# A change to a kernel

A Trainium2 kernel in raw Bass. Each change is traced through the code before it is run; then its result is given, and at the end why.

## The inputs

From the reference program:

~~~python
D_MODEL = 1024
BATCH = 1
SEQ = 512
DEPTH = 1
D_MIX = D_MODEL
D_CONF = D_MIX // 4
D_ATT = D_MIX // 4
D_SC = D_MIX // 4
D_POOL = D_MIX - D_CONF - D_ATT - D_SC
HEAD_DIM = 64
N_ATT_HEADS = D_ATT // HEAD_DIM
CONF_KERNEL = 31
SC_KERNEL = 3
POOL_WINDOWS = (2, 4, 8, 16)
N_POOL_GROUPS = len(POOL_WINDOWS)
POOL_GROUP_DIM = D_POOL // N_POOL_GROUPS
D_FF = 4 * D_MODEL
D_PLE = 256
Q_BLOCK = 128
EPS = 1e-6
SPLITS = (2 * D_CONF, D_ATT, D_ATT, D_ATT, N_ATT_HEADS, D_SC, D_SC, D_SC, D_POOL)
D_IN = sum(SPLITS)
SPLIT_IDX = tuple(int(s) for s in np.cumsum(SPLITS)[:-1])
HQ_A = 8
HKV_A = 2
DH_A = 64
WINDOW = 128
BLOCK_A = 128
H_B = 4
DK_B = 128
DV_B = 256
GK_RANK = 16
GATE_NORMALIZER = 16.0
CHUNK_B = 64
SUB_B = 16
D_FF_2 = 2816
CONV_W = 3
QA_W = HQ_A * DH_A
KVA_W = HKV_A * DH_A
QKB_W = H_B * DK_B
VB_W = H_B * DV_B
SPLITS_2 = (QA_W, KVA_W, KVA_W, QKB_W, QKB_W, VB_W, VB_W, GK_RANK, D_MODEL, D_MODEL)
_drawn_inputs = setup_inputs
def setup_inputs(seed=0):
    out = dict(first_inputs(seed))
    for name, value in second_inputs(seed + 1).items():
        if name != "x":
            out[name + "_2"] = value
    return out
def setup_inputs(seed=0):
    import zlib
    import numpy as np
    out = dict(_drawn_inputs(seed))
    spreads = {}
    factors = {'b_forget': 8.0,
     'conf_ln_g': 3.285,
     'conf_ln_b': 8.0,
     'pool_scale': 2.877,
     'g_ple_pre': 5.432,
     'ln_mix_g_2': 3.074,
     'q_norm_g_2': 8.0,
     'k_norm_g_2': 8.0,
     'sinks_2': 200.0,
     'b_gk_2': 7.726,
     'gla_norm_g_2': 7.176,
     'ln_ffn_g_2': 2.71,
     'conv_b_2': 8.0}
    for name, (base, spread) in spreads.items():
        noise = np.random.default_rng([zlib.crc32(name.encode()), seed]).standard_normal(out[name].shape)
        drawn = base * np.exp(spread * noise) if base else spread * noise
        out[name] = jnp.asarray(drawn.astype(out[name].dtype))
    for name, factor in factors.items():
        out[name] = (out[name] * factor).astype(out[name].dtype)
    return out
~~~

## The kernel

This version passes the check below. Parts that the changes do not touch are left out, as marked.

~~~python
import concourse.bass as bass
from concourse import mybir
from contextlib import ExitStack
import numpy as np
F32 = mybir.dt.float32
F32R = mybir.dt.float32r
I32 = mybir.dt.int32
U32 = mybir.dt.uint32
ACT = mybir.ActivationFunctionType
ALU = mybir.AluOpType
AX = mybir.AxisListType
T = 512
# ... lines 13 to 121 left out
        self.before = before
# ... lines 123 to 132 left out
class Order:
    def __init__(self, sections=()):
        self.found = []
        self.cut = set()
# ... lines 137 to 186 left out
    def say(self, *step):
        self.steps.append(step)
# ... lines 189 to 229 left out
        before = max((q for q in self.pair_units if q < c), default=None)
# ... lines 231 to 250 left out
    def block(self, tile, spec, x, first, last, rows=128):
        self.say("mm", tile, self.weight(spec), x, first, last, rows)
        self.tick()
    def tile(self, specs, xs):
        t = self.ring()
        for j, (spec, x) in enumerate(zip(specs, xs)):
            self.block(t, spec, x, j == 0, j == len(specs) - 1)
        return t
    def pair(self, s, first, second, f, post):
# ... lines 260 to 262 left out
        for spec in (first, second):
# ... lines 264 to 267 left out
        p.before = self.in_stage.get(s)
# ... lines 269 to 387 left out
    def paced(self, *steps):
        def take():
            for step in steps:
                step()
                yield 1
        g = take()
        next(g)
        self.beside(g)
# ... lines 396 to 404 left out
    def head(self, s, ready, specs, mid):
        x = "A" + s
# ... lines 407 to 491 left out
    def head_halves(self, s, post, specs, mid):
        sums, spread, make, pending, when, place = post
        x = "A" + s
# ... lines 495 to 574 left out
    def mixer1(self, ready):
        fm = lambda c0: column("w_in", c0)
        A = [("A1", j) for j in range(8)]
# ... lines 578 to 603 left out
        t = self.tile(fm(128), A)
# ... lines 605 to 607 left out
        def pool(j):
            t = self.tile(fm(1284 + 768 + 128 * j), A)
# ... lines 610 to 613 left out
        for j in range(2):
            for what, c0 in (("sc_c", 512), ("sc_h", 0), ("sc_b", 256)):
                t = self.tile(fm(1284 + c0 + 128 * j), A)
# ... lines 617 to 724 left out
    def mlp1(self, post):
        A = [("A2", j) for j in range(8)]
        fu = lambda f: column("w_up", 128 * f)
# ... lines 728 to 730 left out
        out = self.head_halves("2", post, [fu(f) for f in range(6)], self.wide(fu(6), "A2"))
        self.paced(*(lambda f=f: up(f, out[f]) for f in range(7)))
        for f in range(7, 10):
            if f == 8:
                self.beside(self.forms("2"))
            t = self.tile(fu(f), A)
# ... lines 737 to 747 left out
        def down(g, first, pairs_at):
            taken = 0
            f0, f1 = DOWN[g]
            for m in range(8):
                t = self.ring()
                for f in range(f0, f1):
                    if taken in pairs_at:
# ... lines 755 to 758 left out
                        q = first + 2 * pairs_at.index(taken)
                        self.pair("2", fu(q), fu(q + 1), q, post)
# ... lines 761 to 766 left out
            if taken in pairs_at:
                q = first + 2 * pairs_at.index(taken)
                self.pair("2", fu(q), fu(q + 1), q, post)
# ... lines 770 to 776 left out
        self.paced(lambda: None, lambda: None, lambda: None, lambda: self.say("ple_in"))
# ... lines 778 to 801 left out
        def parts_of(a, *ms):
            first = a not in sums_in
            if first:
                sums_in[a] = self.bank(4)
            self.say("sum_parts", "p3", sums_in[a], a, ms, first, 7 in ms)
# ... lines 807 to 834 left out
    def mixer2(self, post):
        name = "w_in_2"
        A = [("A4", j) for j in range(8)]
# ... lines 838 to 859 left out
        for h in range(4):
            t = self.tile(fm(at("kb", 128 * h)), A)
# ... lines 862 to 871 left out
        for h in range(4):
            t = self.tile(fm(at("qb", 128 * h)), A)
# ... lines 874 to 880 left out
        for m in range(8):
            if m == 4:
                self.finish(lambda: self.moved)
            t = self.tile(fm(at("rb", 128 * m)), A)
# ... lines 885 to 892 left out
        def gate_a(m):
            t = self.tile(fm(at("ga", 128 * m)), A)
# ... lines 895 to 907 left out
        def gate(m):
            t = self.tile(fm(at("gb", 128 * m)), A)
# ... lines 910 to 1002 left out
                self.say("lv_ref", lv + 1)
                yield 1
            n = 2 if lv == 1 else 1
            for k in range(n):
                got = [self.ring(), self.ring()]
                self.say("lv_mm", lv, k, got)
                yield 1
                for q in range(2):
                    self.say("lv_put", lv, 2 * k + q, got[q])
                    self.close(got[q])
                if lv < 6 and k == 0:
                    yield 1
                    self.say("lv_exp", lv + 1)
                yield (2 if lv < 6 else 3) if k == n - 1 else 1
        self.say("st_ref")
        yield 3
        for hh in range(4):
            t = self.ring()
            self.say("diag_mm", hh, t)
            if hh == 0:
                self.say("st_scale0")
            yield 1
            self.say("diag_put", hh, t)
            self.close(t)
            yield 1
        self.say("st_scale1")
        yield 3
        for n in range(3):
            t = self.ring()
            self.say("st_turn", n, t)
            self.close(t)
            if n == 2:
                self.moved = True
            yield 3
            for q in range(2):
                t = self.ring()
                self.say("st_mm", n, q, t)
                self.close(t)
            yield 3
        for hh in range(4):
            for eh in range(2):
                t = self.ring()
                self.say("gla_out", hh, eh, t)
                self.close(t)
                self.yb += 1
            yield 2
        while self.ya < 4:
            yield 2
        t = self.bank(6)
        for hh in range(6):
            if hh < 4:
                self.say("gn_square", hh)
                yield 3
            if hh > 1:
                self.say("gn_sum", hh - 2, t)
        self.say("gn_rsqrt", t)
        yield 6
        for hh in range(4):
            while self.silu < 2 * hh + 2:
                yield 1
            b = self.bank(4 + hh % 2)
            self.say("gn_spread", hh, b)
            yield 2
            for eh in range(2):
                self.say("gn_out", hh, eh, b)
                if 2 * hh + eh >= 2:
                    self.say("gn_lo", 2 * hh + eh - 2)
            self.gated = hh == 3
            yield 2
        self.say("gn_lo", 6)
        self.say("gn_lo", 7)
    def mlp2(self, ready):
        A = [("A5", j) for j in range(8)]
        fa = lambda f: column("w_ffn_in_2", 128 * f)
        fu = lambda f: column("w_ffn_in_2", 2816 + 128 * f)
        self.say("clear4")
        out = self.head("5", ready, [fa(0), fa(1), fu(0), fu(1), fa(2), fu(2)], self.wide(fa(3), "A5"))
        def first(f, t):
            self.say("ffn_a", f, t)
            self.close(t)
# ... lines 1083 to 1094 stand in the diff
            if f > 5:
                self.paced(lambda: None, lambda: self.say("ffn_split", f))
        def post(p):
            f = p.f
            self.say("ffn_first", p)
            self.say("ffn_second", p)
            self.close(p.x)
            yield 1
            self.say("ffn_tap", f)
            yield 2
            self.say("ffn_taps", f)
            yield 3
            self.say("ffn_silu", f)
            yield 1
            self.say("ffn_mul", f)
            yield 2 if f == 21 else 10
            self.say("ffn_split", f)
        def pair(f):
            self.pair("5", fa(f), fu(f), f, post)
        def down(n):
            fs = range(*DOWN2[n])
            for m in range(8):
                t = self.ring()
                if n == 3:
                    self.say("y_base", m)
                for f in fs:
                    self.block(t, block("w_ffn_out_2", 128 * f, 128 * m), ("F2", f), f == fs[0], f == fs[-1])
                    if f == fs[-1]:
                        self.say("down2", m, t, n)
                        self.close(t)
                    if len(self.plan) % CH == 0:
                        yield
        def chunks(g, n):
            for _ in range(n):
                next(g)
        for f in range(4, 8):
            if f == 5:
                self.beside(self.forms("5", 4))
            plain(f)
        self.align()
        d0, d1, d2 = (down(n) for n in range(3))
        chunks(d0, 1)
        self.say("t_split", "5", 4)
        chunks(d0, 1)
        self.finish()
        self.banks = (0, 1, 2, 3, 6, 7)
        for f in range(8, 22):
            pair(f)
            chunks(d0 if f < 10 else d1 if f < 16 else d2, 1)
        self.finish()
        for _ in down(3):
            pass
class Memory:
    def __init__(self, nc, dram, psum):
        self.nc = nc
        self.dram = dram
        self.bank = psum
        self.top = 1152
        f = self.fixed
        self.H = f("H", [128, 8, T])
        self.AH = f("AH", [128, 8, T], F32R)
        self.AL = f("AL", [128, 8, T], F32R)
        self.WR = f("WR", [128, NRAW, CH * 128])
        self.WH = f("WH", [128, NW, CH * 128], F32R)
        self.WL = f("WL", [128, NW, CH * 128], F32R)
        self.C = f("C", [128, N_CONST])
        self.PM = f("PM", [128, N_PARAM])
        self.GKU = f("GKU", [80, 512])
        self.NR = f("NR", [128, 416])
        self.base = self.top
        at = self.at
        self.RBC1 = at("RBC1", 0, [128, T])
        self.BH = at("BH", 2, [128, 8, T], F32R)
        self.BL = at("BL", 18, [128, 8, T], F32R)
        self.UP = at("UP", 34, [128, 2, 30 + T])
        self.ST1 = at("ST1", 38.25, [128, 64])
        self.ACC = at("ACC", 38.5, [128, 2, T])
        self.RSQ = at("RSQ", 40.5, [128, T])
        self.SG = at("SG", 42.5, [128, 2, T])
        self.QA1 = at("QAUG", 46.5, [66, 4, T])
# ... lines 1175 to 1282 left out
    def x(self, kind, j):
        h, l = {"A": (self.AH, self.AL), "B1": (self.BH, self.BL), "D1": (self.DH, self.DL), "C1": (self.CHh, self.CLl),
                "F1": (self.FH1, self.FL1), "P1": (self.PH, self.PL), "Y2": (self.YAH, self.YAL),
                "Z2": (self.YBH, self.YBL), "M2": (self.MGH, self.MGL), "F2": (self.FH2, self.FL2)}[
                    "A" if kind[0] == "A" else kind]
# ... lines 1288 to 1379 left out
        b, before = order.raw[c], order.raw_before[c]
# ... lines 1381 to 1410 left out
def tensor_program(e, w, order, at, m):
    ident, one = m.c("ident"), m.c("one")
    first = [True]
# ... lines 1414 to 1577 left out
    def sums(n, t, direct, a):
        AC = m.sq(n)[1]
        if first[0]:
            first[0] = False
# ... lines 1582 to 1600 left out
    def sum_parts(n, t, a, ms, first, last):
        P = m.bank[t.bank]
        if first:
            free(t)
        for i in ms:
# ... lines 1606 to 1609 left out
            for q in (2 * a, 2 * a + 1):
                ins = e.matmul(P[:, q:q + 1], m.square(n, i)[:, 128 * q:128 * q + 128], one,
                               start=first and i == ms[0] and q == 2 * a, stop=last and i == ms[-1], skip_group_check=True)
# ... lines 1613 to 1824 left out
def scalar_program(e, w, order, at, m):
# ... lines 1826 to 1872 left out
    def x_hi(s, i, a=None):
# ... lines 1874 to 1876 left out
        e.activation(m.AH[:, i, cols(a)], m.H[:, i, cols(a)], ACT.Copy, scale=m.p(GAIN[s], i)).then_inc(
            *at.up("x_hi", "x_hi", "A" + s, i, parts(a)[0]))
        at.both(a, "x_hi", "A" + s, i)
# ... lines 1880 to 2046 left out
    def ya(j, t):
        w.wait_ge(*at("full", t.id))
        e.activation(m.YA[:, j, :], m.bank[t.bank][:], ACT.Copy).then_inc(*at.up("ya", "ya", j))
        at.also(("ya", j), "read", t.id)
    def lv_exp(lv):
        x = flat(m.EX) if lv < 6 else flat(m.EX)[:, 0:1024]
        w.wait_ge(*at("lv_refq", lv))
        if lv < 6:
            w.wait_ge(*at("lv_refk", lv))
        e.activation(x, x, ACT.Exp, scale=1.0 / 16).then_inc(*at.up("lv_exp", "lv_exp", lv))
    def st_ref():
        w.wait_ge(*at("lv_mm", 5))
        e.activation(flat(m.KT), flat(m.BC), ACT.Exp, scale=1.0 / 16).then_inc(*at.up("st_exp", "st_exp"))
        w.wait_ge(*at("decay3", 3))
        e.activation(m.NR[:, 400:416], halves(flat(m.BC), 128)[:, :, 127], ACT.Exp, scale=1.0 / 16).then_inc(
            *at.up("st_exp", "st_decay"))
    def st_scale0():
        x = flat(m.EX)
        w.wait_ge(*at("st_ref"))
        e.activation(x, x, ACT.Exp, scale=1.0 / 16).then_inc(*at.up("st_exp", "st_kexp"))
    def st_turn(n, t):
        w.wait_ge(*at("full", t.id))
        if n >= 2:
            w.wait_ge(*at("st_mm", n - 2, 1))
        w.wait_ge(*at("st_decay"))
        w.wait_ge(*at("st_q"))
        e.activation(m.BC[:, n % 2, :], m.bank[t.bank][:], ACT.Copy).then_inc(*at.up("st_kd", "st_kd", n))
        at.also(("st_kd", n), "read", t.id)
    def gla_out(hh, eh, t):
        w.wait_ge(*at("full", t.id))
        w.wait_ge(*at("st_k"))
        w.wait_ge(*at("st_q"))
        e.activation(m.G1[:, 2 * hh + eh, :], m.bank[t.bank][:], ACT.Copy).then_inc(*at.up("yb", "yb", 2 * hh + eh))
        at.also(("yb", 2 * hh + eh), "read", t.id)
    def gn_square(hh):
        w.wait_ge(*at("qk_sums", 4))
        for eh in range(2):
            w.wait_ge(*at("yb", 2 * hh + eh))
            e.activation(m.gn_squares(hh)[:, eh, :], m.G1[:, 2 * hh + eh, :], ACT.Square).then_inc(
                *at.up("gn_square", "gn_square", hh, eh))
    def gn_out(hh, eh, t):
        i = 2 * hh + eh
        w.wait_ge(*at("gn_gated", i))
        e.activation(m.YBH[:, i, :], m.G1[:, i, :], ACT.Copy).then_inc(*at.up("x_hi", "x_hi", "Z2", i))
    def vb(q, n, t):
        if n % 2 == 0:
            w.wait_ge(*at("full", t.id))
        w.wait_ge(*at("roots", "4"))
        e.activation(m.VB[:, n, 256 * q:256 * q + 256], m.bank[t.bank][:, 256 * (n % 2):256 * (n % 2) + 256], ACT.Copy,
                     scale=m.roots("4", 4)[1][:, n:n + 1]).then_inc(*at.up("vb", "vb", q, n))
        if n % 2 == 1:
            at.also(("vb", q, n), "read", t.id)
    def rb_silu(i):
        x = m.rs(i)
        w.wait_ge(*at("rb", i))
        e.activation(x, x, ACT.Silu).then_inc(*at.up("rb_silu", "rb_silu", i))
    def ya_split(j):
        w.wait_ge(*at("ya", 3))
        e.activation(m.YAH[:, j, :], m.YA[:, j, :], ACT.Copy).then_inc(*at.up("x_hi", "x_hi", "Y2", j))
    def gate_a(i, t):
        g = m.GA[:, i % 2, :]
        w.wait_ge(*at("gate_a", i))
        e.activation(g, g, ACT.Sigmoid).then_inc(*at.up("gate_sig", "ga_sig", i))
    def gate_b(i, t):
        g = m.GB[:, i % 4, :]
        w.wait_ge(*at("gate_b", i))
        e.activation(g, g, ACT.Sigmoid).then_inc(*at.up("gate_sig", "gb_sig", i))
    def branch_b(i, t):
        w.wait_ge(*at("merged", i))
        e.activation(m.x("M2", i)[0], m.GB[:, i % 4, :], ACT.Copy).then_inc(*at.up("x_hi", "x_hi", "M2", i))
    def ffn_tap(f):
        s = f % 2
        w.wait_ge(*at("ffn_a", f))
        if f >= 2:
            w.wait_ge(*at("ffn_u", f - 2))
        e.activation(m.SS4[:, s, :], m.AP4[:, s, 2:2 + T], ACT.Identity, scale=m.p("conv_w", 3 * f + 2),
                     bias=m.p("conv_b", f)).then_inc(*at.up("ffn_tap", "ffn_tap", f))
    def ffn_silu(f):
        c = m.SS4[:, f % 2, :]
        w.wait_ge(*at("ffn_conv", f))
# ... lines 2127 to 2133 stand in the diff
        e.activation(m.GG4[:, p.f % 2, cols(0)], m.bank[p.x.bank][:, cols(0)], ACT.Copy).then_inc(
            *at.up("snap", "snap", p.id, 4))
        at.also(("snap", p.id, 4), "read", p.x.id)
    def ffn_split(f):
        w.wait_ge(*at("ffn_u", f))
        if f >= FS2:
            n = next(n for n, (a, b) in enumerate(DOWN2) if a <= f - FS2 < b)
            w.wait_ge(*at("down2", n, 7))
        e.activation(m.FH2[:, f % FS2, :], m.GG4[:, f % 2, :], ACT.Copy).then_inc(*at.up("x_hi", "x_hi", "F2", f))
    def ffn_u(f, t):
        if f < 6:
            ffn_split(f)
    run = {"s_snap": s_snap, "up_second": up_second, "t_u": t_u, "t_split": t_split, "up_split": up_split,
           "ffn_tap": ffn_tap, "ffn_silu": ffn_silu, "ffn_second": ffn_second, "ffn_split": ffn_split,
           "load_first": load_first, "w_hi0": w_hi0, "w_hi": w_hi, "x_hi": x_hi, "square": square, "v1": v1, "forget1": forget1, "forget2": forget2, "exp1": exp1, "scale1": scale1,
           "turned1": turned1, "split1": split1, "glu_gate": glu_gate, "ln_square": ln_square, "ln_out": ln_out,
           "pool_hi": pool_hi, "sc_h": sc_h, "sc_b": sc_b, "mix1": mix1, "ple_in": ple_in, "up1": up1, "ple_proj": ple_proj,
           "ple_gate": ple_gate, "gk_weights": gk_weights, "gk_low": gk_low, "va_turn": va_turn, "decay1": decay1, "qk_square": qk_square, "qk_rows": qk_rows,
           "exp2": exp2, "scale2": scale2, "turn2": turn2, "ya": ya, "lv_exp": lv_exp,
           "st_ref": st_ref, "st_scale0": st_scale0, "st_turn": st_turn, "gla_out": gla_out, "gn_square": gn_square,
           "gn_out": gn_out, "vb": vb, "rb_silu": rb_silu, "ya_split": ya_split, "gate_a": gate_a, "gate_b": gate_b,
           "branch_b": branch_b, "ffn_a": ffn_a, "ffn_u": ffn_u}
    for name, *a in order.steps:
        if name in run:
            run[name](*a)
def vector_program(e, w, order, at, m):
    def w_lo0(p):
        s = (slice(0, FIRST), slice(FIRST, CH * 128))[p]
        w.wait_ge(*at("w_hi0", p))
        e.tensor_tensor(m.WL[:, 0, s], m.WR[:, 0, s], m.WH[:, 0, s].bitcast(F32), ALU.subtract).then_inc(
            *at.up("w_lo", "w_lo0", p))
    def w_lo(k):
        kind, c = order.units[k]
        H, L = m.WH[:, k % NW, :].bitcast(F32), m.WL[:, k % NW, :]
        w.wait_ge(*at("w_hi", k))
        if k >= NW:
            w.wait_ge(*at("w_used", k - NW))
        if kind == 3:
            e.tensor_tensor(L[:, 0:512], m.raw(order.raw[c])[:, 512:1024], H[:, 0:512], ALU.subtract).then_inc(
                *at.up("w_lo", "w_lo", k))
        else:
            e.tensor_tensor(L, w_source(m, order, k), H, ALU.subtract).then_inc(*at.up("w_lo", "w_lo", k))
    def s_add(c, j):
        s = dict(order.found)[c]
        x, y, z = m.raw(order.raw[c]), m.raw(order.raw[c + 1]), m.ws(s)
        a11, a12, a21, a22, s1, s2 = x[:, 0:512], x[:, 512:1024], y[:, 0:512], y[:, 512:1024], z[:, 0, :], z[:, 1, :]
        if j == 1:
            w.wait_ge(*at("w_raw", c + 1))
            w.wait_ge(*at("rbc", s))
            if order.units_before(c) is not None:
                w.wait_ge(*at("w_lo", order.units_before(c)))
        elif j < 4:
            w.wait_ge(*at("w_raw", c))
            w.wait_ge(*at("s_add", c, 1))
        else:
            w.wait_ge(*at("s_add", c, 2))
            w.wait_ge(*at("w_lo", order.pair_units[c][0]))
        o, p, q, how = ((s1, a21, a22, ALU.add), (s2, a11, s1, ALU.subtract), (a21, a21, a11, ALU.subtract),
                        (a12, a12, s2, ALU.add))[j - 1]
        e.tensor_tensor(o, p, q, how).then_inc(*at.up("s_add", "s_add", c, j))
    def s_c22(p):
        x = m.snap(p, 3)
        w.wait_ge(*at("snap", p.id, 7))
        if p.s == "5":
            w.wait_ge(*at("x_lo", "F2", p.f - 2))
        e.tensor_tensor(m.GG4[:, p.f % 2, cols(1)] if p.s == "5" else x, x, m.snap(p, 2), ALU.add).then_inc(
            *at.up("s_c22", "s_c22", p.id))
    def s_c11(p, _):
        x = m.snap(p, 0)
        w.wait_ge(*at("s_full", p.id, 2))
        w.wait_ge(*at("snap", p.id, 1))
        e.tensor_tensor(x, x, m.bank[p.y.bank][:, cols(0)], ALU.add).then_inc(*at.up("s_c", "s_c11", p.id))
        at.also(("s_c11", p.id), "read", p.y.id)
    def s_c12(p, _):
        x = m.snap(p, 1)
        w.wait_ge(*at("s_full", p.id, 3))
        w.wait_ge(*at("snap", p.id, 6))
        e.tensor_tensor(x, x, m.bank[p.z.bank][:, cols(0)], ALU.add).then_inc(*at.up("s_c", "s_c12", p.id))
        at.also(("s_c12", p.id), "read", p.z.id)
    def t_2(s):
# ... lines 2214 to 2246 left out
    def x_lo(s, i, a=None):
        for b in parts(a):
            w.wait_ge(*at("x_hi", "A" + s, i, b))
        k = cols(a)
        e.scalar_tensor_tensor(m.AL[:, i, k], m.H[:, i, k], m.p(GAIN[s], i), m.AH[:, i, k].bitcast(F32), ALU.mult,
                               ALU.subtract).then_inc(*at.up("x_lo", "x_lo", "A" + s, i, parts(a)[0]))
        at.both(a, "x_lo", "A" + s, i)
# ... lines 2254 to 2640 left out
    def lv_put(lv, q, t):
# ... lines 2642 to 2644 left out
        if lv == 1:
            w.wait_ge(*at("at_clear"))
            A = m.AT[:, q, :].rearrange("p (n c i) -> p n c i", n=4, i=32)
            B = P[:].rearrange("p (n c i) -> p n c i", n=4, i=32)
            e.tensor_copy(A[0:64, :, 2:4, :], B[0:64, :, 0:2, :]).then_inc(*at.up("lv_put", "lv_put", lv, q, 0))
            e.tensor_copy(A[0:32, :, 1, :], B[64:96, :, 2, :]).then_inc(*at.up("lv_put", "lv_put", lv, q, 1))
            e.tensor_copy(A[64:96, :, 3, :], B[96:128, :, 3, :]).then_inc(*at.up("lv_put", "lv_put", lv, q))
# ... lines 2652 to 2680 left out
            hh = 2 * q + hd
            s = slice(256 * hh, 256 * hh + 256)
            ps = m.bank[t.bank][:, 256 * hd:256 * hd + 256]
            if n == 0:
                w.wait_ge(*at("lv_mm", 6))
                e.tensor_copy(m.ST2[:, 0, s], ps).then_inc(*at.up("state", "state", n, hh))
            else:
                w.wait_ge(*at("state", n - 1, hh))
                w.wait_ge(*at("st_decay"))
                e.scalar_tensor_tensor(m.ST2[:, n, s], m.ST2[:, n - 1, s], m.NR[:, 400 + 4 * hh + n:401 + 4 * hh + n], ps,
                                       ALU.mult, ALU.add).then_inc(*at.up("state", "state", n, hh))
        at.also(("state", n, 2 * q + 1), "read", t.id)
    def gn_rsqrt(t):
        w.wait_ge(*at("full", t.id))
        rsqrt("gn", m.bank[t.bank][:, 0:16], 16, 1.0 / 256)
        at.also(("root0", "gn"), "read", t.id)
    def gn_out(hh, eh, t):
        y = m.G1[:, 2 * hh + eh, :]
        w.wait_ge(*at("full", t.id))
        w.wait_ge(*at("gn_sum", 3))
        e.scalar_tensor_tensor(y, y, m.p("gla_g", eh), m.bank[t.bank][:], ALU.mult, ALU.mult).then_inc(
            *at.up("gn_normed", "gn_normed", 2 * hh + eh))
        if eh == 1:
            at.also(("gn_normed", 2 * hh + 1), "read", t.id)
    def gn_lo(i):
        low("Z2", i, m.G1[:, i, :])
    def rb(i, t):
        if i >= 4:
            w.wait_ge(*at("st_turn", 2))
        scaled(m.rs(i), t, "4").then_inc(*at.up("rb", "rb", i))
        at.also(("rb", i), "read", t.id)
    def ya_split(j):
        low("Y2", j, m.YA[:, j, :])
    def gate_a(i, t):
        if i >= 2:
            w.wait_ge(*at("branch_a", i - 2))
        else:
            w.wait_ge(*at("ya", 3))
        scaled(m.GA[:, i % 2, :], t, "4").then_inc(*at.up("gate_a", "gate_a", i))
        at.also(("gate_a", i), "read", t.id)
    def branch_a(i, t):
        w.wait_ge(*at("full", t.id))
        w.wait_ge(*at("ga_sig", i))
        w.wait_ge(*at("yb", 7))
        if i >= 4:
            w.wait_ge(*at("gn_gated", 7))
        e.tensor_tensor(m.MG[:, i, :], m.bank[t.bank][:], m.GA[:, i % 2, :], ALU.mult).then_inc(
            *at.up("branch_a", "branch_a", i))
        at.also(("branch_a", i), "read", t.id)
    def gate_b(i, t):
        if i >= 4:
            w.wait_ge(*at("x_lo", "M2", i - 4))
        else:
            w.wait_ge(*at("yb", 7))
        scaled(m.GB[:, i % 4, :], t, "4").then_inc(*at.up("gate_b", "gate_b", i))
        at.also(("gate_b", i), "read", t.id)
    def branch_b(i, t):
        g = m.GB[:, i % 4, :]
        w.wait_ge(*at("full", t.id))
        w.wait_ge(*at("gb_sig", i))
        e.tensor_tensor(g, m.bank[t.bank][:], g, ALU.mult).then_inc(*at.up("branch_b", "branch_b", i))
        at.also(("branch_b", i), "read", t.id)
        w.wait_ge(*at("branch_b", i))
        w.wait_ge(*at("branch_a", i))
        e.tensor_tensor(g, g, m.MG[:, i, :], ALU.add).then_inc(*at.up("branch_b", "merged", i))
        low("M2", i, g)
    def mix2(i, t):
        h = m.H[:, i, :]
        w.wait_ge(*at("full", t.id))
        e.tensor_tensor(h, h, m.bank[t.bank][:], ALU.add).then_inc(*at.up("h", "h", "5", i, 0))
        at.both(None, "h", "5", i)
        at.also(("h", "5", i), "read", t.id)
    def ffn_a(f, t):
        s = f % 2
        a, c = m.AP4[:, s, :], m.SS4[:, s, :]
        w.wait_ge(*at("full", t.id))
        w.wait_ge(*at("rbc", "5"))
        if f >= 2:
            w.wait_ge(*at("ffn_conv", f - 2))
        else:
# ... lines 2761 to 2767 stand in the diff
        w.wait_ge(*at("s_c12", p.id))
        w.wait_ge(*at("ffn_conv", f - 2))
        e.tensor_tensor(m.AP4[:, f % 2, 2:2 + T], m.snap(p, 0, 2), m.RBC4[:], ALU.mult).then_inc(
            *at.up("ffn_a", "ffn_a", f))
        at.also(("ffn_a", f), "sn_free", p.id)
    def ffn_mul(f):
        g = m.GG4[:, f % 2, :]
        p = order.pair_of[f]
        w.wait_ge(*at("snap", p, 4))
        w.wait_ge(*at("s_c22", p))
        w.wait_ge(*at("ffn_silu", f))
        e.tensor_tensor(g, g, m.SS4[:, f % 2, :], ALU.mult).then_inc(*at.up("ffn_u", "ffn_u", f))
    def ffn_taps(f):
        s = f % 2
        a, c = m.AP4[:, s, :], m.SS4[:, s, :]
        w.wait_ge(*at("ffn_tap", f))
        e.scalar_tensor_tensor(c, a[:, 1:1 + T], m.p("conv_w", 3 * f + 1), c, ALU.mult, ALU.add).then_inc(
            *at.up("ffn_conv", "ffn_mid", f))
        w.wait_ge(*at("ffn_mid", f))
        e.scalar_tensor_tensor(c, a[:, 0:T], m.p("conv_w", 3 * f), c, ALU.mult, ALU.add).then_inc(
            *at.up("ffn_conv", "ffn_conv", f))
    def ffn_u(f, t):
        g = m.GG4[:, f % 2, :]
        w.wait_ge(*at("full", t.id))
        w.wait_ge(*at("ffn_silu", f))
        if f >= 2:
            w.wait_ge(*at("x_lo", "F2", f - 2))
        e.tensor_tensor(g, m.bank[t.bank][:], m.SS4[:, f % 2, :], ALU.mult).then_inc(*at.up("ffn_u", "ffn_u", f))
        at.also(("ffn_u", f), "read", t.id)
        if 0 < f < 6:
            ffn_split(f - 1)
        if f == 5:
            ffn_split(f)
    def ffn_split(f):
        low("F2", f, m.GG4[:, f % 2, :])
    def down2(i, t, n):
        y, o = m.Y4[:, i, :], m.OT4[:, i % 2, :]
        P = m.bank[t.bank][:]
        w.wait_ge(*at("full", t.id))
        at.also(("full", t.id), "down2", n, i)
        if n == 0:
            e.tensor_copy(y, P).then_inc(*at.up("y4", "y4", 0, i))
            at.also(("y4", 0, i), "read", t.id)
        elif n < 3:
            w.wait_ge(*at("y4", n - 1, i))
            e.tensor_tensor(y, y, P, ALU.add).then_inc(*at.up("y4", "y4", n, i))
            at.also(("y4", n, i), "read", t.id)
        else:
            e.tensor_tensor(o, P, m.RBC4[:], ALU.mult).then_inc(*at.up("y4", "y4_last", i))
            at.also(("y4_last", i), "read", t.id)
            w.wait_ge(*at("y4_last", i))
            w.wait_ge(*at("y4_base", i))
            e.tensor_tensor(y, y, o, ALU.add).then_inc(*at.up("y4", "y4", 3, i))
    def y_base(i):
        y = m.Y4[:, i, :]
        w.wait_ge(*at("y4", 2, i))
        e.tensor_tensor(y, y, m.RBC4[:], ALU.mult).then_inc(*at.up("y4", "y4_scaled", i))
        w.wait_ge(*at("y4_scaled", i))
        e.tensor_tensor(y, y, m.H[:, i, :], ALU.add).then_inc(*at.up("y4", "y4_base", i))
    run = {"s_add": s_add, "s_c22": s_c22, "ffn_first": ffn_first, "ffn_mul": ffn_mul, "ffn_taps": ffn_taps, "ffn_split": ffn_split, "s_c11": s_c11, "s_c12": s_c12, "t_2": t_2, "t_3": t_3, "t_4": t_4, "t_split": t_split, "up_split": up_split,
           "up_second": up_second, "up_first": up_first, "w_lo0": w_lo0, "w_lo": w_lo, "x_lo": x_lo, "rsqrt_norm": rsqrt_norm, "rbc": rbc, "residual": residual, "qk1": qk1,
           "forget_in": forget_in, "forget0": forget0, "forget2": forget2, "mask1": mask1, "scale1": scale1,
           "split1": split1, "glu_gate": glu_gate, "glu": glu, "dwconv": dwconv, "ln_mean": ln_mean,
           "ln_center": ln_center, "ln_var": ln_var, "ln_out": ln_out, "pool_in": pool_in,
           "pool_lo": pool_lo, "sc_c": sc_c, "sc_h": sc_h, "sc_taps": sc_taps, "sc_b": sc_b, "mix1": mix1, "ple_in": ple_in, "up1": up1,
           "down1": down1, "ple_gate": ple_gate, "ple_gated": ple_gated, "ple_sum": ple_sum, "qk2": qk2, "gk_rest": gk_rest, "gk_low": gk_low, "gk_split": gk_split, "va_in": va_in,
           "gk_up": gk_up, "decay0": decay0, "decay2": decay2, "decay3": decay3, "kb": kb, "qb": qb,
           "qk_rsqrt": qk_rsqrt, "qk_norm": qk_norm, "sinks": sinks, "mask2": mask2, "scale2": scale2, "lv_ref": lv_ref,
           "lv_scale": lv_scale, "lv_put": lv_put, "st_ref": st_ref, "st_scale1": st_scale1, "diag_put": diag_put,
           "st_mm": st_mm, "gn_rsqrt": gn_rsqrt, "gn_out": gn_out, "gn_lo": gn_lo, "rb": rb, "ya_split": ya_split,
           "gate_a": gate_a, "branch_a": branch_a, "gate_b": gate_b, "branch_b": branch_b, "mix2": mix2, "ffn_a": ffn_a,
           "ffn_u": ffn_u, "down2": down2, "y_base": y_base}
    for name, *a in order.steps:
        if name in run:
            run[name](*a)
def gpsimd_program(e, w, order, at, m):
    before = [None]
    def turn():
        if before[0] is not None:
            w.wait_ge(*at(*before[0]))
    def did(*event):
        before[0] = event
# ... lines 2850 to 3043 left out
def build(nc, dram):
    with ExitStack() as ctx:
        psum = [ctx.enter_context(nc.psum_tensor(f"P{i}", [128, T], F32)) for i in range(8)]
        first = Order()
        first.program()
        order = Order(first.found)
# ... lines 3050 to 3129 left out
~~~

## The check

Each version is built for the chip and then run in the instruction-level simulator with its race detector on. The run must end, and the outputs must be finite and agree with the reference within bounds. A version can fail by a data race, a semaphore race, a deadlock, NaN or inf, wrong values, a read of memory that it has not written, or a refusal by the build. The simulator fills memory that was never written with NaN and refuses most reads of bytes that still belong to an earlier tile.

## Change 1, to the kernel above

~~~diff
--- before.py
+++ after.py
@@ -1083,12 +1083,16 @@
         def second(f, t):
             self.say("ffn_u", f, t)
             self.close(t)
-        self.paced(lambda: first(0, out[0]), lambda: first(1, out[1]), lambda: second(0, out[2]),
-                   lambda: second(1, out[3]), lambda: first(2, out[4]), lambda: second(2, out[5]),
-                   lambda: first(3, out[6]))
+        def conv(f):
+            self.say("ffn_taps", f)
+            self.say("ffn_silu", f)
+        self.paced(lambda: first(0, out[0]), lambda: first(1, out[1]), lambda: conv(0), lambda: conv(1),
+                   lambda: second(0, out[2]), lambda: second(1, out[3]), lambda: first(2, out[4]),
+                   lambda: first(3, out[6]), lambda: conv(2), lambda: conv(3), lambda: second(2, out[5]))
         second(3, self.tile(fu(3), A))
         def plain(f):
             first(f, self.tile(fa(f), A))
+            self.paced(lambda: None, lambda: None, lambda: conv(f))
             t = self.tile(fu(f), A)
             second(f, t)
             self.last_plain["5"] = t
@@ -2127,7 +2131,6 @@
         e.activation(c, c, ACT.Silu).then_inc(*at.up("ffn_silu", "ffn_silu", f))
     def ffn_a(f, t):
         ffn_tap(f)
-        ffn_silu(f)
     def ffn_second(p):
         w.wait_ge(*at("s_full", p.id, 4))
         w.wait_ge(*at("x_lo", "F2", p.f - 2))
@@ -2761,7 +2764,6 @@
             w.wait_ge(*at("clear4", s))
         e.tensor_tensor(a[:, 2:2 + T], m.bank[t.bank][:], m.RBC4[:], ALU.mult).then_inc(*at.up("ffn_a", "ffn_a", f))
         at.also(("ffn_a", f), "read", t.id)
-        ffn_taps(f)
     def ffn_first(p):
         f = p.f
         w.wait_ge(*at("s_c11", p.id))
~~~

### Trace

1. The hunks, in order.
   - `mlp2`: a new helper `conv(f)` says `ffn_taps` and `ffn_silu`. The paced list after the head grows from 7 steps to 11. `plain(f)` gets a paced `conv(f)` between its two tiles.
   - Scalar `ffn_a`: loses `ffn_silu(f)` and keeps `ffn_tap(f)`.
   - Vector `ffn_a`: loses `ffn_taps(f)`.
   - Buffers involved: AP4, SS4 and GG4, slot f % 2. Events involved: `ffn_a`, `ffn_tap`, `ffn_mid`, `ffn_conv`, `ffn_silu`, `ffn_u`. No shape or allocation changes.

2. Are the new step names dispatched? Scalar `run` has `"ffn_silu": ffn_silu` and vector `run` has `"ffn_taps": ffn_taps`. Both names already serve the pairs, so each `say` reaches its function.

3. Could f=2 overwrite a slot too early? Vector `ffn_a(2)` writes AP4 slot 0 after `w.wait_ge(*at("ffn_conv", f - 2))`, that is conv 0. Scalar `ffn_tap(2)` writes SS4 slot 0 after `ffn_u` 0. In the listed order, conv(0) and second(0) come before first(2). For f=3, conv 1 and `ffn_u` 1 also come earlier. No data is clobbered in the listed order.

4. The RAW chain within one f: `ffn_taps` waits `ffn_tap` f, the second tap waits `ffn_mid`, `ffn_silu` waits `ffn_conv`, and `ffn_u` waits `ffn_silu`. Every link has a semaphore. This matters because the Trainium skill says the VectorE drain does not make a same-engine read-after-write safe. What remains is whether the steps are said in the listed order relative to code outside the list.

5. How does `paced` run? `take()` runs a step and then does `yield 1`. `next(g)` performs step 0 at once, and `self.beside(g)` leaves the rest to later ticks. `block` calls `self.tick()` once per block, and `tile` makes one block per (spec, x). A has 8 entries, so `self.tile(fu(3), A)` gives 8 ticks. The bodies of `tick` and `beside` are left out. The printed reading is one tick per yielded unit.

6. The old list as a check: step 0 at once, then six more steps in six ticks. The seventh step, `first(3, out[6])`, falls inside the eight blocks of `fu(3)`, before `second(3, ...)`. So the old length fits, which agrees with one step per block. A rate of one step per 8-block chunk would have put `first(3)` after `second(3)`.

7. The new list by hand.
   - At once: first(0).
   - Ticks 1 to 4: first(1), conv(0), conv(1), second(0).
   - Ticks 5 to 8: second(1), first(2), first(3), conv(2).
   - The tile ends here. Still pending are conv(3) and second(2, out[5]), which need ticks 9 and 10.
   - `second(3, self.tile(fu(3), A))` calls `second` as soon as the tile returns, and nothing printed between flushes the generator.

   So `ffn_u` 3 is said before `ffn_taps` 3, `ffn_silu` 3 and `ffn_u` 2. Those would be said only within the `fa(4)` tile.

8. What does the machine do with that? The vector program walks `order.steps` in order. At `ffn_u(3)` it stops at `w.wait_ge(*at("ffn_silu", f))` with f=3. The scalar `ffn_silu(3)` waits `ffn_conv` 3. That increment comes from vector `ffn_taps(3)`, which sits behind the blocked wait on the same in-order queue. The vector engine waits for scalar, and scalar waits for a vector instruction that is not yet issued.

9. A second knot: `ffn_u(3)` also waits `x_lo` F2 1. Vector `ffn_split(1)` is called from `ffn_u(2)` through `if 0 < f < 6: ffn_split(f - 1)`. That step is also said after `ffn_u(3)`, so this wait cannot be met either.

10. `plain(f)`: first(f), then two empty steps and conv(f), the first at once and the other two in two ticks of `fu(f)`. conv(f) therefore falls at the second block, before `second(f, t)`. For f=4 to 7 this list fits. The pairs from f=8 keep their own `ffn_taps` and `ffn_silu` and are unchanged.

11. Weighing: slot reuse and operands are sound, and the late `plain` steps fit. The fault is the list of 11 steps against 8 ticks, which leaves conv(3) behind second(3) on the vector queue. If the unseen `tick` paces this way, the cycle exists on every schedule. It would be caught as a simulator stall. The forecast is a deadlock. The doubt lies in the unseen `tick` and `beside`, which would have to advance faster than one step per block.

Verdict before the run: it deadlocks (chance of passing: 20 in 100).

### Result

The version deadlocked.

~~~text
DeadlockException: Deadlock detected!
simulate(): machine quiescent with 43 timeline(s) still parked — deadlock:
  core 0 I-11478: parked on SemWait { wait: SyncWait { sync_type: semaphore, id: 230, ant_name: Some("s_ffn_u"), wait_mode: sem_ge_imm, wait_value: Some(3), wait_reg: None }, receive_overhead_ns: 8 }
  core 0 I-14500: parked on SemWait { wait: SyncWait { sync_type: semaphore, id: 168, ant_name: Some("s_ffn_silu"), wait_mode: sem_ge_imm, wait_value: Some(4), wait_reg: None }, receive_overhead_ns: 11 }
  core 0 I-15787: parked on SemWait { wait: SyncWait { sync_type: semaphore, id: 96, ant_name: Some("barrier_Pool_Activation_PE_DVE_SP_gather"), wait_mode: sem_ge_imm, wait_value: Some(4), wait_reg: None }, receive_overhead_ns: 8 }
  core 0 I-710: parked on SemWait { wait: SyncWait { sync_type: semaphore, id: 169, ant_name: Some("s_w_lo"), wait_mode: sem_ge_imm, wait_value: Some(186), wait_reg: None }, receive_overhead_ns: 0 }
  core 0 I-7750: parked on SemWait { wait: SyncWait { sync_type: semaphore, id: 169, ant_name: Some("s_w_lo"), wait_mode: sem_ge_imm, wait_value: Some(186), wait_reg: None }, receive_overhead_ns: 29 }
[cut]
~~~

## Trying a fix

Steps 7 and 8: `s_ffn_silu` at 4 is vector's wait for `ffn_silu` 3. `s_ffn_u` at 3 is likely scalar's `ffn_split(3)`, with `ffn_u` 3 counted third. The cut message's `s_w_lo` waits follow. `conv(3)` and `second(2)` must precede `second(3)`; the paced list owns that order.

~~~diff
--- before.py
+++ after.py
@@ -1087,7 +1087,7 @@
             self.say("ffn_taps", f)
             self.say("ffn_silu", f)
-        self.paced(lambda: first(0, out[0]), lambda: first(1, out[1]), lambda: conv(0), lambda: conv(1),
-                   lambda: second(0, out[2]), lambda: second(1, out[3]), lambda: first(2, out[4]),
-                   lambda: first(3, out[6]), lambda: conv(2), lambda: conv(3), lambda: second(2, out[5]))
+        self.paced(lambda: first(0, out[0]), lambda: first(1, out[1]), lambda: (conv(0), conv(1)),
+                   lambda: (second(0, out[2]), second(1, out[3])), lambda: (first(2, out[4]), first(3, out[6])),
+                   lambda: (conv(2), conv(3)), lambda: second(2, out[5]))
         second(3, self.tile(fu(3), A))
         def plain(f):
~~~

The eleven actions keep their order but form seven paced steps, the length that fitted the eight blocks of `fu(3)` before. `ffn_silu` 3, `ffn_u` 2 and `x_lo` F2 1 then precede `ffn_u` 3 on their queues. Slot waits are unchanged and still cover reuse. Remaining risks are bank order in the unseen `ring`, and `conv(f)` in `plain(f)` beside the unseen `forms` pacing, which the first stall may have hidden. Chance of passing: 87 in 100.

The patched version passed the check.

The pass confirms that the regrouped list puts `conv(3)` and `second(2, out[5])` ahead of `second(3, ...)`; the patched version was not run on a chip. It cures the fault and keeps the split of taps from `ffn_a`. It gives up spreading those steps one per tick: four of the seven now take two actions each. The forecast's seven-step fit leans on the left-out `tick`.

## Why change 1 failed

The rule comes from the code: each engine program walks `order.steps` in order, so a wait placed before its own producer on that queue, directly or through another engine's queue, is never met. In the original kernel `ffn_a` called taps and silu itself, and its seven paced steps fitted the tile's eight ticks.

A chip would hang too (not run): the cycle is in the semaphore waits, and the Trainium skill page on debugging hangs names unsatisfiable waits as a cause.

The trace in hindsight. The forecast of a deadlock was right. Step 7 decided it, with nine of the 11 steps said before `second(3, ...)`. Steps 5 to 7 rested on the left-out bodies of `tick` and `beside`, taking one step per block. The deadlock agrees with that rate; the pass of the patched version, with seven steps, does not fix the rate exactly.

Step 8 left out that scalar parks too, on `ffn_split(3)` waiting `ffn_u` 3, with `ffn_silu(3)` queued behind it. Step 9's second knot, `x_lo` F2 1, is real by the code but comes after the `ffn_silu` wait. The patched version lacks it, since `second(2, out[5])` is the last of the seven paced steps and is said before `second(3, ...)`.

To carry over. When steps are added to a paced list, count the steps against the ticks of the tile that drains it, and check that every producer step is still said before any step outside the list that waits on it on the same in-order queue, directly or through another engine's queue.
